# A change to a kernel

A Trainium2 kernel in Tile. Each change is traced through the code before it is run; then its result is given, and at the end why.

## The inputs

From the reference program:

~~~python
D_MODEL = 2048
BATCH = 1
SEQ = 256
DEPTH = 2
N_MIXERS = 2
N_CONV_LAYERS = (DEPTH + 1) // 2
N_SB_LAYERS = DEPTH // 2
N_HEADS = 16
HEAD_DIM = D_MODEL // N_HEADS
CONV_WIDTH = 31
FFN_CONV_WIDTH = 3
D_FF = 5632
BLOCK_Q = 128
RMS_EPS = 1e-6
LN_EPS = 1e-5
kernel_name = "hybrid_conformer_stickbreaking_convffn_adaln"
_drawn_inputs = setup_inputs
def setup_inputs(seed: int = 0) -> dict:
    key = jax.random.key(seed)
    ks = jax.random.split(key, 24)
    D, F = D_MODEL, D_FF
    nrm = jax.random.normal
    f32 = jnp.float32
    return {
        'x': nrm(ks[0], (BATCH, SEQ, D), f32),
        'c': nrm(ks[1], (BATCH, D), f32),
        'mix_norm_g': 1.0 + 0.01 * nrm(ks[2], (DEPTH, D), f32),
        'mix_mod_w': nrm(ks[3], (DEPTH, D, 3 * D), f32) * (0.5 * D ** -0.5),
        'mix_mod_b': 0.01 * nrm(ks[4], (DEPTH, 3 * D), f32),
        'cv_pw1_w': nrm(ks[5], (N_CONV_LAYERS, D, 2 * D), f32) * D ** -0.5,
        'cv_pw1_b': 0.01 * nrm(ks[6], (N_CONV_LAYERS, 2 * D), f32),
        'cv_dw_w': nrm(ks[7], (N_CONV_LAYERS, CONV_WIDTH, D), f32) * CONV_WIDTH ** -0.5,
        'cv_dw_b': 0.01 * nrm(ks[8], (N_CONV_LAYERS, D), f32),
        'cv_ln_g': 1.0 + 0.01 * nrm(ks[9], (N_CONV_LAYERS, D), f32),
        'cv_ln_b': 0.01 * nrm(ks[10], (N_CONV_LAYERS, D), f32),
        'cv_pw2_w': nrm(ks[11], (N_CONV_LAYERS, D, D), f32) * D ** -0.5,
        'cv_pw2_b': 0.01 * nrm(ks[12], (N_CONV_LAYERS, D), f32),
        'sb_qkv_w': nrm(ks[13], (N_SB_LAYERS, D, 3 * D), f32) * D ** -0.5,
        'sb_o_w': nrm(ks[14], (N_SB_LAYERS, D, D), f32) * D ** -0.5,
        'ffn_norm_g': 1.0 + 0.01 * nrm(ks[15], (DEPTH, D), f32),
        'ffn_mod_w': nrm(ks[16], (DEPTH, D, 3 * D), f32) * (0.5 * D ** -0.5),
        'ffn_mod_b': 0.01 * nrm(ks[17], (DEPTH, 3 * D), f32),
        'ffn_up_w': nrm(ks[18], (DEPTH, D, 2 * F), f32) * D ** -0.5,
        'ffn_dw_w': nrm(ks[19], (DEPTH, FFN_CONV_WIDTH, 2 * F), f32) * FFN_CONV_WIDTH ** -0.5,
        'ffn_dw_b': 0.01 * nrm(ks[20], (DEPTH, 2 * F), f32),
        'ffn_down_w': nrm(ks[21], (DEPTH, F, D), f32) * F ** -0.5,
        'final_norm_g': 1.0 + 0.01 * nrm(ks[22], (D,), f32),
    }
def setup_inputs(seed=0):
    import zlib
    import numpy as np
    out = dict(_drawn_inputs(seed))
    spreads = {}
    factors = {'mix_norm_g': 8.0,
     'mix_mod_b': 5.209,
     'cv_pw1_b': 8.0,
     'cv_dw_b': 8.0,
     'cv_ln_g': 8.0,
     'cv_ln_b': 21.606,
     'cv_pw2_b': 8.0,
     'ffn_norm_g': 8.0,
     'ffn_mod_b': 5.09,
     'ffn_dw_b': 8.0,
     'final_norm_g': 32.481}
    for name, (base, spread) in spreads.items():
        noise = np.random.default_rng([zlib.crc32(name.encode()), seed]).standard_normal(out[name].shape)
        drawn = base * np.exp(spread * noise) if base else spread * noise
        out[name] = __import__('jax').numpy.asarray(drawn.astype(out[name].dtype))
    for name, factor in factors.items():
        out[name] = (out[name] * factor).astype(out[name].dtype)
    return out
~~~

## The kernel

This version passes the check below. Parts that the changes do not touch are left out, as marked.

~~~python
import math
from contextlib import ExitStack
import numpy as np
import concourse.bass as bass
import concourse.tile as tile
from concourse import mybir
from concourse._compat import with_exitstack
F32 = mybir.dt.float32
F32R = mybir.dt.float32r
AF = mybir.ActivationFunctionType
ALU = mybir.AluOpType
PSUM = bass.MemoryType.PSUM
P = 128
PB = 8
PW = PB * P
RMS_EPS = 1e-6
LN_EPS = 1e-5
FIRST = 4
STAGGER = 2
POOL_TAPS = 12
POOL_TAPS = (11, 12)
PRODUCTS = 16
HEAD = 16
UBUFS = 9
M0 = 8
MOD_AHEAD = 2
ROWS = 2
RATES = {"pw2": (0.7, 0.0), "up": (0.25, 0.25), "down": (0.4, 0.0), "qk": (0.3, 0.0), "v": (0.3, 0.0),
         "o": (0.3, 0.0), "up00a": (0.0, 0.0), "qk0a": (0.0, 0.0)}
PRIORITY = 100
def plan(nbs, kts, first, stagger=4):
    seq = []
    if first > 1:
        head, nbs = nbs[:first], nbs[first:]
        s = min(stagger, len(kts) // 2)
        seq += [(n, k) for k in kts[:len(kts) - s] for n in head]
        seq += [(n, k) for n in head for k in kts[len(kts) - s:]]
    return seq + [(n, k) for n in nbs for k in kts]
class Cfg:
    def __init__(self, D, T, H, F, CW, FW):
        self.D, self.T, self.H, self.F, self.CW, self.FW = D, T, H, F, CW, FW
        KD = self.KD = D // P
        KF = self.KF = F // P
        self.GH = 4
        self.rows0 = min(ROWS, KD // 4)
        def columns(items):
            cols, n = {}, 0
            for name, k in items:
                cols[name] = (n, n + k)
                n += k
            return cols, n
        items = []
        items += [("mix_g1", KD), ("mix_b1", 3 * KD)]
# ... lines 54 to 78 left out
        GH = self.GH
# ... lines 80 to 93 left out
def hybrid_trunk(ctx: ExitStack, tc: tile.TileContext, cfg: Cfg, io: dict):
    nc = tc.nc
    D, T, H = cfg.D, cfg.T, cfg.H
    KD, KF, CW, FW = cfg.KD, cfg.KF, cfg.CW, cfg.FW
    NT = T // P
    SC = 1.0 / math.sqrt(D // H)
    const = ctx.enter_context(tc.tile_pool(name="const", bufs=1))
    xpool = ctx.enter_context(tc.tile_pool(name="xpool", bufs=1))
    hpool = ctx.enter_context(tc.tile_pool(name="hpool", bufs=1))
    raw_pool = ctx.enter_context(tc.tile_pool(name="raw", bufs=6))
    w_pool = ctx.enter_context(tc.tile_pool(name="wsplit", bufs=4))
    tmp = ctx.enter_context(tc.tile_pool(name="tmp", bufs=2))
    mpool = ctx.enter_context(tc.tile_pool(name="mpool", bufs=3))
    acc = ctx.enter_context(tc.tile_pool(name="acc", bufs=5, space=PSUM))
    aux = ctx.enter_context(tc.tile_pool(name="aux", bufs=1, space=PSUM))
    def psum_acc():
        return acc.tile([P, 512], F32, name="ps")
    def psum_a():
        return aux.tile([P, 512], F32, name="auxa")
    def psum_b():
        return aux.tile([P, 512], F32, name="auxb", bufs=2)
    def t256(name="t", bufs=6):
        return tmp.tile([P, T], F32, name=name, bufs=bufs)
    xall = xpool.tile([P, KD * T], F32, name="x")
    xs = [xall[:, k * T:(k + 1) * T] for k in range(KD)]
    csr = const.tile([P, D], F32, name="csr")
    par = const.tile([P, cfg.ncols], F32, name="par")
    cst = const.tile([P, P + 16], F32, name="cst")
    tri = cst[:, 0:P]
    sel = cst[:, P:P + 16]
    ones_d = const.tile([P, P], F32, name="ones_d")
    nc.vector.memset(ones_d, 1.0 / D)
    ones = const.tile([P, P], F32, name="ones")
    nc.vector.memset(ones, 1.0)
    eps_r = const.tile([P, 1], F32, name="eps_r")
    nc.vector.memset(eps_r, RMS_EPS)
    eps_l = const.tile([P, 1], F32, name="eps_l")
    nc.vector.memset(eps_l, LN_EPS)
    one_c = const.tile([P, 1], F32, name="one_c")
    nc.vector.memset(one_c, 1.0)
    cpar = {}
    def pc(name, i0=0, n=None):
        if name in cfg.ccols:
            t, (a, b) = cpar["t"], cfg.ccols[name]
        else:
            t, (a, b) = par, cfg.cols[name]
        return t[:, a:b] if n is None else t[:, a + i0:a + i0 + n]
    side = []
    fill = []
    pace = {"rate": 0.0, "credit": 0.0, "side": 0.0, "steps": 0.0, "heads": 2}
    def advance(gens, k):
        for g in list(gens[:k]):
            if next(g, "end") == "end":
                gens.remove(g)
    def tick():
        pace["steps"] += pace["side"]
        while pace["steps"] >= 1.0:
            pace["steps"] -= 1.0
            advance(side, pace["heads"])
        pace["credit"] += pace["rate"]
        while pace["credit"] >= 1.0:
            pace["credit"] -= 1.0
            advance(fill, 1)
    def in_order(n0):
        last = {}
        for ins in list(nc.cur_bb.bb.instructions)[n0:]:
            if ins.engine in last:
                tc.add_manual_dep(ins, last[ins.engine].name,
                                  mybir.DependencyInfo(mybir.DependencyClass.NoSync, mybir.DependencyReason.DATA),
                                  reason="in_order")
            if ins.engine in (nc.tensor.engine, nc.vector.engine, nc.scalar.engine, nc.gpsimd.engine):
                last[ins.engine] = ins
    def drain(gens):
        while gens:
            advance(gens, 1)
    stream = [(name, i) for name in cfg.order for i in range(-(-len(cfg.plans[name]) // PB))]
    raws, parts = [], []
    look = {"at": 0, "load": 1, "split": 1}
    def load(src, dst):
        tc.keep_in_program_order(nc.sync.dma_start(dst, src))
    def load_next():
        name, i = stream[len(raws)]
        blocks = cfg.plans[name][i * PB:(i + 1) * PB]
        n = len(blocks) * P
        v = raw_pool.tile([P, PW], F32, name="raw")
        load(io["w_" + name][i, :, :n], v[:, :n])
        raws.append((blocks, v, n))
    def split_next():
        blocks, v, n = raws[len(parts)]
        if stream[len(parts)][0] == "pw1":
            parts.append((blocks, v, None))
            return
        wh = w_pool.tile([P, PW], F32R, name="wh")
        wl = w_pool.tile([P, PW], F32R, name="wl")
        nc.scalar.copy(wh[:, :n], v[:, :n])
        nc.vector.tensor_tensor(wl[:, :n], v[:, :n], wh[:, :n].bitcast(F32), op=ALU.subtract)
        parts.append((blocks, wh, wl))
    def pieces(name):
        for i in range(-(-len(cfg.plans[name]) // PB)):
            at = look["at"]
            assert stream[at] == (name, i)
            look["at"] += 1
            while len(raws) < min(len(stream), at + 1 + look["load"]):
                load_next()
            while len(parts) < min(len(stream), at + 1 + look["split"]):
                split_next()
            yield parts[at]
    def set_rate(name):
        for stem, rate in RATES.items():
            if name.startswith(stem):
                pace["rate"], pace["credit"] = rate
    def gemm(name, xh, xl, done, after=None, width=None, halves=0):
        set_rate(name)
        left, ps, paired = {}, {}, []
        for nb, _ in cfg.plans[name]:
            left[nb] = left.get(nb, 0) + 1
        for blocks, wh, wl in pieces(name):
            for b, (nb, kt) in enumerate(blocks):
                first = nb not in ps
                if first and len(ps) < halves:
                    first = not paired
                    bank = psum_acc() if first else paired.pop()
                    ps[nb] = bank[:, 0:T] if first else bank[:, T:2 * T]
                    if first:
                        paired.append(bank)
                elif first:
                    ps[nb] = psum_acc()[:, :width or T]
                o = ps[nb]
                left[nb] -= 1
                c = slice(b * P, (b + 1) * P)
                nc.tensor.matmul(o, wh[:, c], xh[kt], start=first, stop=False, skip_group_check=halves > 0)
                nc.tensor.matmul(o, wh[:, c], xl[kt], start=False, stop=False, skip_group_check=halves > 0)
                nc.tensor.matmul(o, wl[:, c], xh[kt], start=False, stop=left[nb] == 0, skip_group_check=halves > 0)
                if left[nb] == 0:
                    with tc.high_priority(offset=PRIORITY):
                        done(nb, ps[nb])
            (after or tick)()
    modv = {m: const.tile([P, 3 * KD], F32, name=f"v_{m}") for m in ("mix0", "ffn0", "mix1", "ffn1")}
    mt_at = {"mix0": list(range(2 * KD)), "ffn0": list(range(4 * cfg.rows0, KD)) + list(range(2 * KD, 3 * KD))}
    mr_at = {"mix0": list(range(2 * KD // 4, 3 * KD // 4)),
             "ffn0": list(range(cfg.rows0)) + list(range(KD // 4, 2 * KD // 4))}
    bname = {"mix0": "mix_b0", "ffn0": "ffn_b0", "mix1": "mix_b1", "ffn1": "ffn_b1"}
    gname = {"mix0": "mix_g0", "ffn0": "ffn_g0", "mix1": "mix_g1", "ffn1": "ffn_g1"}
    macc = const.tile([P, 3 * KD], F32, name="macc")
    moda, have = {}, set()
    def mod_load(m, nb):
        v = mpool.tile([P, D], F32, name="mraw")
        load(io["mt_" + m][mt_at[m].index(nb) if m in mt_at else nb], v)
        return v
    def mod_reduce(m, nb, v):
        nc.vector.tensor_tensor_reduce(out=v, in0=v, in1=csr, scale=1.0, scalar=0.0, op0=ALU.mult, op1=ALU.add,
                                       accum_out=macc[:, nb:nb + 1])
    def mod_sum(m, nb, n):
        nc.vector.tensor_tensor(modv[m][:, nb:nb + n], macc[:, nb:nb + n], pc(bname[m], nb, n), op=ALU.add)
    def mod_scale(m, k0, n):
        if m not in moda:
            moda[m] = const.tile([P, KD], F32, name="a_" + m)
        nc.vector.scalar_tensor_tensor(moda[m][:, k0:k0 + n], modv[m][:, KD + k0:KD + k0 + n], 1.0,
                                       pc(gname[m], k0, n), op0=ALU.add, op1=ALU.mult)
    def mod_part(m, part, first=0):
        ahead = []
        for nb in range(part * KD + first, (part + 1) * KD):
            ahead.append((nb, mod_load(m, nb)))
            if len(ahead) > 1:
                mod_reduce(m, *ahead.pop(0))
            yield
        mod_reduce(m, *ahead.pop(0))
        mod_sum(m, part * KD + first, KD - first)
        if part == 1:
            mod_scale(m, 0, KD)
        have.add((m, part))
        yield
    def need(m, *parts):
        while not all((m, p) in have for p in parts):
            advance(fill, 1)
    def gate(m, nb):
        return modv[m][:, 2 * KD + nb:2 * KD + nb + 1]
    def h_tiles(i):
        return [hpool.tile([P, T + 2], F32R, name=f"{n}{i}") for n in ("hh", "hl")]
    def split_act(t, hh, hl, bias=None):
        if bias is None:
            nc.scalar.copy(hh, t)
            nc.vector.tensor_tensor(hl, t, hh.bitcast(F32), op=ALU.subtract)
        else:
            nc.scalar.activation(hh, t, AF.Identity, bias=bias)
            nc.vector.scalar_tensor_tensor(hl, t, bias, hh.bitcast(F32), op0=ALU.add, op1=ALU.subtract)
    class Rms:
        def __init__(self):
            self.n = 0
            self.sum = tmp.tile([P, T], F32, name="sumsq", bufs=1)
        def add(self, x, engine=nc.gpsimd):
            sq = self.sum if self.n == 0 else t256()
            nc.scalar.activation(sq, x, AF.Square)
            self.n += 1
            self.last = sq
            if 1 < self.n < KD:
                engine.tensor_tensor(self.sum, self.sum, sq, op=ALU.add)
        def rstd(self):
            ps = psum_b()
            nc.tensor.matmul(ps[:, :T], ones_d, self.sum, start=True, stop=False)
            nc.tensor.matmul(ps[:, :T], ones_d, self.last, start=False, stop=True)
            return rstd_of(ps, eps_r)
    def act_tables(name):
        tc.keep_in_program_order(nc.scalar.preload_act_table_set(name))
    def rstd_of(ps, eps):
        std = t256()
        nc.scalar.activation(std, ps[:, :T], AF.Sqrt, bias=eps)
        rs = tmp.tile([P, T], F32, name="rstd", bufs=1)
        nc.vector.reciprocal(rs, std)
        return rs
    def modulate_tile(m, kt, rs, pool=False):
        t = t256()
        hh, hl = [v[:, :T] for v in h_tiles(kt)]
        a, b = moda[m][:, kt:kt + 1], modv[m][:, kt:kt + 1]
        if pool:
            nc.gpsimd.tensor_tensor(t, xs[kt], rs, op=ALU.mult)
            nc.scalar.activation(t, t, AF.Identity, bias=b, scale=a)
            split_act(t, hh, hl)
        else:
            nc.vector.scalar_tensor_tensor(t, xs[kt], a, rs, op0=ALU.mult, op1=ALU.mult)
            split_act(t, hh, hl, bias=b)
        return hh, hl
    class Entry:
        def __init__(self, m):
            self.m, self.rms, self.raw, self.h = m, Rms(), {}, {}
            self.rs, self.shifted = None, 0
        def add(self, kt):
            need(self.m, 1)
            self.rms.add(xs[kt])
            a = moda[self.m][:, kt:kt + 1]
            hh, hl = h_tiles(kt)
            nc.scalar.activation(hh[:, :T], xs[kt], AF.Copy, scale=a)
            nc.vector.scalar_tensor_tensor(hl[:, :T], xs[kt], a, hh[:, :T].bitcast(F32), op0=ALU.mult, op1=ALU.subtract)
            self.raw[kt] = hh, hl
            if (self.m, 0) in have:
                self.shift()
        def shift(self):
            for kt in range(self.shifted, len(self.raw)):
                hh, hl = self.raw[kt]
                b = modv[self.m][:, kt:kt + 2]
                nc.scalar.copy(hh[:, T:], b)
                nc.vector.tensor_tensor(hl[:, T:], b, hh[:, T:].bitcast(F32), op=ALU.subtract)
            self.shifted = len(self.raw)
        def product(self, name, done, table=None):
# ... lines 338 to 353 left out
            def scaled(nb, ps):
                b = tmp.tile([P, 2], F32, name="bcol", bufs=4)
                t = t256()
                nc.vector.tensor_copy(b, ps[:, T:T + 2])
                nc.vector.tensor_tensor(t, ps[:, :T], self.rs, op=ALU.mult)
                nc.scalar.activation(t, t, AF.Identity, bias=b[:, 0:1])
                done(nb, t)
            gemm(name, [self.raw[k][0] for k in range(KD)], [self.raw[k][1] for k in range(KD)], scaled, after=after,
                 width=T + 2)
            return [self.h[k][0] for k in range(KD)], [self.h[k][1] for k in range(KD)]
    with ExitStack() as cv:
        cpool = cv.enter_context(tc.tile_pool(name="conv", bufs=1))
        early = ExitStack()
        cpool2 = early.enter_context(tc.tile_pool(name="conv2", bufs=1))
        cpar["t"] = cpool.tile([P, cfg.nccols], F32, name="cpar")
        crow = mpool.tile([P, D], F32, name="mraw")
# ... lines 370 to 374 left out
        for kt in range(KD):
            rms.add(xs[kt], nc.vector)
        for k in range(0, D, 512):
            ps = psum_acc()
            nc.tensor.matmul(ps, ones[0:1, :], crow[0:1, k:k + 512], start=True, stop=True)
            nc.scalar.activation(csr[:, k:k + 512], ps, AF.Silu)
        rs = rms.rstd()
        cs = cpool.tile([P, KD], F32, name="cs")
        nc.scalar.activation(cs, pc("c"), AF.Silu)
        hot = cpool.tile([P, KD, 63], F32, name="hot")
        nc.vector.memset(hot, 0.0)
        nc.vector.tensor_copy(hot[:, :, 31:32], cs.unsqueeze(2))
        rows_of = [("mix0", 2 * KD // 4, KD // 4), ("ffn0", KD // 4, KD // 4), ("ffn0", 0, cfg.rows0)]
        row_chunks = [(m, c0 + i, k0) for m, c0, n in rows_of for i in range(n) for k0 in range(0, KD, 4)]
        row_tiles = []
        def row_tile():
            while row_chunks and len(row_tiles) < 1 + MOD_AHEAD:
                m, c, k0 = row_chunks.pop(0)
                v = mpool.tile([P, 4 * 512], F32, name="mraw")
                load(io["mr_" + m][mr_at[m].index(c), :, k0 * 512:(k0 + 4) * 512], v)
                row_tiles.append(v)
            return row_tiles.pop(0)
        def mod_rows(m, c0, n):
            ps = psum_a()
            for i in range(n):
                for k0 in range(0, KD, 4):
                    v = row_tile()
                    first, last = i == 0 and k0 == 0, i == n - 1 and k0 + 4 >= KD
                    for g in range(4):
                        nc.tensor.matmul(ps[32 * g:32 * g + 32, :], hot[:, k0 + g, 31 - i:63 - i],
                                         v[:, g * 512:(g + 1) * 512], start=first, stop=last,
                                         tile_position=(0, 32 * g))
                    yield
            rows = cpool.tile([P, 512], F32, name="rows")
            nc.scalar.copy(rows, ps)
            yield
            ps2 = psum_a()
            for b in range(4):
                nc.tensor.matmul(ps2[:, b * n:(b + 1) * n], rows[:, b * P:(b + 1) * P], sel[:, :n],
                                 start=True, stop=True)
            o = modv[m][:, c0 * 4:(c0 + n) * 4].rearrange("p (c b) -> p b c", b=4)
            bias = pc(bname[m], c0 * 4, n * 4).rearrange("p (c b) -> p b c", b=4)
            nc.vector.tensor_tensor(o, ps2[:, :4 * n].rearrange("p (b c) -> p b c", b=4), bias, op=ALU.add)
        def mods0():
            yield from mod_rows(*rows_of[0])
            nc.vector.tensor_tensor(gb, modv["mix0"][:, 2 * KD:3 * KD], pc("pw2_b"), op=ALU.mult)
            have.add(("mix0", 2))
            yield
            yield from mod_rows(*rows_of[1])
            mod_scale("ffn0", 0, KD)
            have.add(("ffn0", 1))
            yield
            yield from mod_rows(*rows_of[2])
            yield from mod_part("ffn0", 0, 4 * cfg.rows0)
        gb = cpool.tile([P, KD], F32, name="gb")
        ready = {"k": 0}
        ys = [cpool.tile([P, T], F32, name=f"y{j}") for j in range(KD)]
        for kt in range(KD):
            nc.gpsimd.tensor_tensor(ys[kt], xs[kt], rs, op=ALU.mult)
        hf = [hpool.tile([P, T + 2], F32R, name=f"hh{kt}")[:, :T].bitcast(F32) for kt in range(KD)]
        act_tables("sigmoid_and_others")
        def start_tile():
            kt = ready["k"]
            if kt == KD:
                return
            for nb in (KD + kt, kt):
                mod_reduce("mix0", nb, mod_load("mix0", nb))
                mod_sum("mix0", nb, 1)
            mod_scale("mix0", kt, 1)
            nc.scalar.activation(hf[kt], ys[kt], AF.Identity, bias=modv["mix0"][:, kt:kt + 1],
                                 scale=moda["mix0"][:, kt:kt + 1])
            ready["k"] += 1
        PADW = CW - 1
        us = [cpool2.tile([P, PADW + T], F32, name=f"u{i}") for i in range(UBUFS)]
        for u in us:
            nc.gpsimd.memset(u[:, :PADW], 0.0)
        m1 = cpool2.tile([P, T], F32, name="m1")
        dm = cpool.tile([P, T], F32, name="dm")
        banks, left = {}, {}
        homes = [psum_b, psum_acc, psum_b, psum_a] + [psum_acc] * 4
        def pw1_piece(piece):
            blocks, w, _ = piece
            for b, (nb, kt) in enumerate(blocks):
                j = nb % KD
                first = j not in banks
                if first:
                    banks[j], left[j] = (homes.pop(0) if homes else psum_acc)(), 2 * KD
                left[j] -= 1
                nc.tensor.matmul(banks[j][:, nb // KD * T:(nb // KD + 1) * T], w[:, b * P:(b + 1) * P], hf[kt],
                                 start=first, stop=left[j] == 0, skip_group_check=True)
        def gate_act(j):
            sg = t256()
            nc.scalar.activation(sg, banks[j][:, T:2 * T], AF.Sigmoid, bias=pc("pw1_b", j + KD, 1))
            return sg
        def gate_mul(j, sg):
            nc.vector.scalar_tensor_tensor(us[j % UBUFS][:, PADW:], banks.pop(j)[:, :T], pc("pw1_b", j, 1), sg,
                                           op0=ALU.add, op1=ALU.mult)
        tap = lambda j, k: pc("cdw", j * CW + k, 1)
        conv_ps = {}
        def conv_first(j):
            conv_ps[j] = psum_b()[:, :T]
            nc.scalar.activation(conv_ps[j], us[j % UBUFS][:, PADW:], AF.Identity, bias=pc("cdb", j, 1),
                                 scale=tap(j, PADW))
        def conv_tap(j, k):
            nc.vector.scalar_tensor_tensor(conv_ps[j], us[j % UBUFS][:, k:k + T], tap(j, k), conv_ps[j],
                                           op0=ALU.mult, op1=ALU.add)
        prods = {}
        def conv_prod(j, i):
            pr = hpool.tile([P, T + 2], F32R, name=f"hl{(sum(prods.values())) % PRODUCTS}")[:, :T].bitcast(F32)
            prods[j] = prods.get(j, 0) + 1
            nc.scalar.activation(pr, us[j % UBUFS][:, i:i + T], AF.Copy, scale=tap(j, i))
            return pr
        def conv_sum(j):
            nc.vector.tensor_tensor(ys[j], ys[j], conv_ps.pop(j), op=ALU.add)
        st = {}
        def y_sum(j):
            if j in (0, M0):
                st["b"] = psum_acc()
            nc.tensor.matmul(st["b"][:, :T], ones_d, ys[j], start=j in (0, M0), stop=j in (M0 - 1, KD - 1))
        def first_mean():
            nc.scalar.activation(m1, st["b"][:, :T], AF.Copy, scale=KD / M0)
            nc.vector.tensor_tensor(dm, st["b"][:, :T], m1, op=ALU.subtract)
            st["sq"] = psum_acc()
        def y_centre(j):
            nc.vector.tensor_tensor(ys[j], ys[j], m1, op=ALU.subtract)
        def y_square(j):
            sq = t256()
            nc.scalar.activation(sq, ys[j], AF.Square)
            return sq
        def y_square_sum(j, sq):
            nc.tensor.matmul(st["sq"][:, :T], ones_d, sq, start=j == 0, stop=j == KD - 1)
        start_tile()
        pw1 = pieces("pw1")
        for i in range(KD * HEAD // PB):
            pw1_piece(next(pw1))
            if (i + 1) % (HEAD // PB) == 0:
                start_tile()
        fill.append(mods0())
        look["load"], look["split"] = 5, 3
        load(io["params"], par)
        load(io["consts"], cst)
        here = len(nc.cur_bb.bb.instructions)
        NH = HEAD // 2
        gates_at = {}
        for i in range(NH, KD):
            gates_at.setdefault(min(2 * (i - NH) + 2, i - 1), []).append(i)
        centred, squares, squared = 0, [], []
        sgs = {j: gate_act(j) for j in range(2)}
        for j in range(2):
            gate_mul(j, sgs.pop(j))
        conv_first(0)
        for _ in range(4):
            pw1_piece(next(pw1))
        for c in range(KD):
            np_ = POOL_TAPS[c > M0]
            nd = PADW - np_
            late = gates_at.get(c, [])
            if c == M0 + 1:
                first_mean()
            squared, squares = [(j, y_square(j)) for j in squares], []
            prev = None
            made = 0
            for s in range(nd):
                conv_tap(c, np_ + s)
                while made < min(np_, (s + 1) * np_ // (nd - 4) + 1):
                    pr = conv_prod(c, made)
                    if made == 1:
                        nc.gpsimd.tensor_tensor(ys[c], prev, pr, op=ALU.add)
                    elif made > 1:
                        nc.gpsimd.tensor_tensor(ys[c], ys[c], pr, op=ALU.add)
                    prev = pr
                    made += 1
                if c == 0 and s % 2 == 1 and 2 + s // 2 < NH:
                    j = 2 + s // 2
                    gate_mul(j, gate_act(j))
                if c < KD - 2 and s in (0, nd // 2):
                    pw1_piece(next(pw1))
                if s == 2 or s == nd // 2 + 2 and c % 2 == 0:
                    advance(fill, 1)
                if s == 10 and c > 0:
                    conv_sum(c - 1)
                if s == 12:
                    for j in late:
                        sgs[j] = gate_act(j)
                if s == 15:
                    for j in late:
                        gate_mul(j, sgs.pop(j))
                if s == (16 if c + 1 in late else 11) and c + 1 < KD:
                    conv_first(c + 1)
                if s in (12, 14, 16) and c > M0 and centred < c:
                    y_centre(centred)
                    squares.append(centred)
                    centred += 1
            if c > 0:
                y_sum(c - 1)
            for j, sq in squared:
                y_square_sum(j, sq)
        squared = [(j, y_square(j)) for j in squares]
        conv_sum(KD - 1)
        for j in range(centred, KD):
            y_centre(j)
            squared.append((j, y_square(j)))
        for j, sq in squared[:-1]:
            y_square_sum(j, sq)
        y_sum(KD - 1)
        y_square_sum(*squared[-1])
        act_tables("sqrt_and_others")
        in_order(here)
        for _ in range(8):
            advance(fill, 1)
        nc.vector.tensor_tensor(dm, dm, st["b"][:, :T], op=ALU.add)
        var = t256()
        nc.scalar.activation(var, dm, AF.Square)
        nc.vector.tensor_tensor(var, st["sq"][:, :T], var, op=ALU.subtract)
        rs = rstd_of(var, eps_l)
        act_tables("silu_and_others")
        nc.vector.tensor_tensor(dm, dm, rs, op=ALU.mult)
        early.close()
        zpool = cv.enter_context(tc.tile_pool(name="z", bufs=1))
        zs = []
        for j in range(KD):
            t = t256()
            nc.gpsimd.tensor_tensor(t, ys[j], rs, op=ALU.mult)
            nc.vector.tensor_tensor(t, t, dm, op=ALU.subtract)
            nc.scalar.activation(t, t, AF.Silu, bias=pc("ln_b", j, 1), scale=pc("ln_g", j, 1))
            zs.append([zpool.tile([P, T], F32R, name=f"{n}{j}") for n in ("zh", "zl")])
            split_act(t, *zs[j])
        entry = Entry("ffn0")
        def pw2_done(nb, ps):
            need("mix0", 2)
            t = t256()
            nc.scalar.activation(t, ps[:, :T], AF.Identity, bias=gb[:, nb:nb + 1], scale=gate("mix0", nb))
            nc.vector.tensor_tensor(xs[nb], xs[nb], t, op=ALU.add)
            entry.add(nb)
        act_tables("sqrt_and_others")
        gemm("pw2", [z[0] for z in zs], [z[1] for z in zs], pw2_done, halves=8)
        drain(fill)
    def ffn(i, entry, out):
        m = f"ffn{i}"
        NG = KF // 2 + 1
        with ExitStack() as fs:
            gpool = fs.enter_context(tc.tile_pool(name=f"g{i}", bufs=1))
            gh, gl = [None] * KF, [None] * KF
            pend = {}
            def conv3(ps, nb):
                y = t256()
                w = lambda k: pc(f"fdw{i}", nb * FW + k, 1)
                nc.scalar.activation(y, ps[:, :T], AF.Identity, bias=pc(f"fdb{i}", nb, 1), scale=w(FW - 1))
                for k in range(FW - 1):
                    s = FW - 1 - k
                    nc.vector.scalar_tensor_tensor(y[:, s:], ps[:, :T - s], w(k), y[:, s:],
                                                   op0=ALU.mult, op1=ALU.add)
                return y
            def up_done(nb, ps):
                pend[nb] = conv3(ps, nb)
                j = nb % KF
                if not (j in pend and j + KF in pend):
                    return
                yg, yv = pend.pop(j), pend.pop(j + KF)
                s = t256()
                nc.scalar.activation(s, yg, AF.Silu)
                nc.vector.tensor_tensor(s, s, yv, op=ALU.mult)
                gh[j] = gpool.tile([P, T], F32R, name=f"gh{j % NG}")
                gl[j] = gpool.tile([P, T], F32R, name=f"gl{j % NG}")
                nc.scalar.copy(gh[j], s)
                nc.vector.tensor_tensor(gl[j], s, gh[j].bitcast(F32), op=ALU.subtract)
            def down_done(h):
                def done(nb, ps):
                    nc.vector.scalar_tensor_tensor(xs[nb], ps[:, :T], gate(m, nb), xs[nb],
                                                   op0=ALU.mult, op1=ALU.add)
                    if h == 1 and i == 0:
                        out.add(nb)
                    elif h == 1:
                        out.add(xs[nb])
                        nc.scalar.activation(xs[nb], xs[nb], AF.Copy, scale=pc("fin_g", nb, 1))
                return done
            hh, hl = entry.product(f"up{i}0a", up_done)
            gemm(f"up{i}0b", hh, hl, up_done)
            gemm(f"up{i}1a", hh, hl, up_done)
            need(m, 2)
            gemm(f"down{i}0", gh, gl, down_done(0))
            gemm(f"up{i}1b", hh, hl, up_done)
            act_tables("sqrt_and_others")
            gemm(f"down{i}1", gh, gl, down_done(1))
    def mods1():
        yield from mod_part("ffn0", 2)
        for m, part in (("mix1", 1), ("mix1", 0), ("mix1", 2), ("ffn1", 1), ("ffn1", 0), ("ffn1", 2)):
            yield from mod_part(m, part)
    fill.append(mods1())
    entry1 = Entry("mix1")
    ffn(0, entry, entry1)
    pace["side"] = 1.0
    with ExitStack() as at:
        apool = at.enter_context(tc.tile_pool(name="attn", bufs=1))
        t2 = at.enter_context(tc.tile_pool(name="attn2", bufs=2))
        GH = cfg.GH
        VN = GH * P
        oh, ol = [None] * H, [None] * H
        CO = T + P
        qk, vs = {}, {}
        tri_r = apool.tile([P, P], F32R, name="tri_r")
        nc.scalar.copy(tri_r, tri)
        def attention(h):
# ... lines 678 to 682 left out
            e = t2.tile([P, CO], F32, name="e", bufs=3)
            nc.scalar.activation(e, z, AF.Abs)
            nc.scalar.activation(e, e, AF.Exp, scale=-1.0)
            lg = t2.tile([P, CO], F32, name="lg")
            nc.scalar.activation(lg, e, AF.Ln, bias=one_c)
            mk = t2.tile([P, CO], F32, name="e", bufs=3)
            nc.vector.scalar_tensor_tensor(mk, z, 0.0, lg, op0=ALU.max, op1=ALU.add)
            nc.vector.scalar_tensor_tensor(lg, z, 0.0, lg, op0=ALU.min, op1=ALU.subtract)
            for c0 in (0, T):
                nc.gpsimd.affine_select(out=mk[:, c0:c0 + P], in_=mk[:, c0:c0 + P], pattern=[[1, P]],
                                        compare_op=ALU.is_gt, fill=0.0, base=0, channel_multiplier=-1)
            mh = t2.tile([P, CO], F32R, name="mh", bufs=1)
            ml = t2.tile([P, CO], F32R, name="ml", bufs=1)
            yield
            nc.scalar.copy(mh, mk)
            nc.vector.tensor_tensor(ml, mk, mh.bitcast(F32), op=ALU.subtract)
            yield
            yield
            sp = psum_b()
            nc.tensor.matmul(sp[:, :CO], tri_r, mh, start=True, stop=False)
            nc.tensor.matmul(sp[:, :CO], tri_r, ml, start=False, stop=False)
            nc.tensor.matmul(sp[:, P:T], ones, mk[:, T:CO], start=False, stop=True)
            nc.vector.tensor_tensor(lg, lg, sp[:, :CO], op=ALU.subtract)
            a = t2.tile([P, CO], F32, name="e", bufs=3)
            nc.scalar.activation(a, lg, AF.Exp)
            for c0 in (0, T):
                nc.gpsimd.affine_select(out=a[:, c0:c0 + P], in_=a[:, c0:c0 + P], pattern=[[1, P]],
                                        compare_op=ALU.is_gt, fill=0.0, base=0, channel_multiplier=-1)
            yield
            yield
            op = psum_b()
            nc.tensor.matmul(op[:, 0:P], v[:, 0, vc:vc + P], a[:, 0:P], start=True, stop=True)
            nc.tensor.matmul(op[:, P:T], v[:, 0, vc:vc + P], a[:, P:T], start=True, stop=False)
            nc.tensor.matmul(op[:, P:T], v[:, 1, vc:vc + P], a[:, T:CO], start=False, stop=True)
            oh[h] = apool.tile([P, T], F32R, name=f"oh{h}")
            ol[h] = apool.tile([P, T], F32R, name=f"ol{h}")
            nc.scalar.copy(oh[h], op[:, :T])
            nc.vector.tensor_tensor(ol[h], op[:, :T], oh[h].bitcast(F32), op=ALU.subtract)
        def start_head(h):
            if h in qk and H + h in qk and h // GH in vs:
                side.append(attention(h))
        def qk_done(nb, ps):
            if nb < H:
                t = t2.tile([P, T], F32, name="q", bufs=2)
                nc.scalar.activation(t, ps[:, :T], AF.Copy, scale=SC)
            else:
                t = t2.tile([P, T], F32, name="k", bufs=3)
                nc.vector.tensor_copy(t, ps[:, :T])
            qk[nb] = t
            start_head(nb % H)
        def v_product(g):
# ... lines 734 to 736 left out
            KP = PB // GH
            for blocks, wh, wl in pieces(name):
                for k in range(len(blocks) // GH):
                    kt = blocks[k * GH][1]
                    w = slice(k * VN, (k + 1) * VN)
                    for t in range(NT):
                        xh, xl = hh[kt][:, t * P:(t + 1) * P], hl[kt][:, t * P:(t + 1) * P]
                        o = vps[t][:, :VN]
                        nc.tensor.matmul(o, xh, wh[:, w], start=kt == 0, stop=False)
                        nc.tensor.matmul(o, xh, wl[:, w], start=False, stop=False)
                        nc.tensor.matmul(o, xl, wh[:, w], start=False, stop=kt == KD - 1)
                tick()
            v = t2.tile([P, NT, VN], F32, name="v")
# ... lines 750 to 764 left out
        def o_done(nb, ps):
            nc.vector.scalar_tensor_tensor(xs[nb], ps[:, :T], gate("mix1", nb), xs[nb], op0=ALU.mult, op1=ALU.add)
            entry.add(nb)
# ... lines 768 to 779 left out
def _cols(v):
    return np.ascontiguousarray(np.asarray(v).reshape(-1, P).T)
def _pack(w, seq):
    K, N = w.shape
    w4 = w.reshape(K // P, P, N // P, P)
    n = -(-len(seq) // PB)
    out = np.zeros((n, P, PB, P), np.float32)
    for i, (nb, kt) in enumerate(seq):
        out[i // PB, :, i % PB] = w4[kt, :, nb]
    return out.reshape(n, P, PW)
def _rows(w, n):
    K, N = w.shape
    return np.ascontiguousarray(w.reshape(K // P, P, N // n, n).transpose(2, 1, 0, 3)).reshape(N // n, P, -1)
def layout(inp, H):
    inp = {k: np.asarray(v) for k, v in inp.items()}
    x = inp["x"][0]
    T, D = x.shape
    F = inp["ffn_down_w"].shape[1]
    CW, FW = inp["cv_dw_w"].shape[1], inp["ffn_dw_w"].shape[1]
    cfg = Cfg(D, T, H, F, CW, FW)
    KD, KF = cfg.KD, cfg.KF
    par = np.zeros((P, cfg.ncols), np.float32)
    cpar = np.zeros((P, cfg.nccols), np.float32)
    def put(name, a):
        s, e = cfg.cols[name]
        par[:, s:e] = a
    def cput(name, a):
        s, e = cfg.ccols[name]
        cpar[:, s:e] = a
# ... lines 809 to 861 left out
def build(nc, cfg, arrays):
    io = {k: nc.dram_tensor(f"in_{k}", v.shape, F32, kind="ExternalInput").ap() for k, v in arrays.items()}
    io["out"] = nc.dram_tensor("out_0", (cfg.KD // 2, P, 2 * cfg.T), F32, kind="ExternalOutput").ap()
    with tile.TileContext(nc) as tc:
        hybrid_trunk(tc, cfg, io)
def unpack(cfg, o):
    o = o.reshape(cfg.KD // 2, P, 2, cfg.T).transpose(0, 2, 1, 3).reshape(cfg.D, cfg.T)
    return np.ascontiguousarray(o.T).reshape(1, cfg.T, cfg.D)
N_HEADS = 16
def kernel(**inputs):
    import concourse.bacc as bacc
    from concourse.bass_utils import run_bass_kernel_spmd as run
    cfg, arrays = layout(inputs, N_HEADS)
    nc = bacc.Bacc("TRN2", target_bir_lowering=False, num_devices=1, dynamic_dma_scratch_size=1024)
    build(nc, cfg, arrays)
    r = run(nc, [{f"in_{k}": v for k, v in arrays.items()}], core_ids=[0])
    return unpack(cfg, r.results[0]["out_0"])
~~~

## The check

Each version is built for the chip and then run in the instruction-level simulator with its race detector on. The run must end, and the outputs must be finite and agree with the reference within bounds. A version can fail by a data race, a semaphore race, a deadlock, NaN or inf, wrong values, a read of memory that it has not written, or a refusal by the build. The simulator fills memory that was never written with NaN and refuses most reads of bytes that still belong to an earlier tile. Tile gives a tile its slot at its first write; tiles of one tag take their slots in the order in which the code first writes them, while other ready work may be reordered; a deadlock over slots is found when the kernel is built.

## Change 1, to the kernel above

~~~diff
--- before.py
+++ after.py
@@ -17,9 +17,9 @@
 LN_EPS = 1e-5
 FIRST = 4
 STAGGER = 2
-POOL_TAPS = 12
-POOL_TAPS = (11, 12)
+POOL_TAPS = 11
 PRODUCTS = 16
+SKEW = {"h": (3, 0), "z": (1, 7), "g0": (4, 4), "g1": (2, 6), "o": (0, 3)}
 HEAD = 16
 UBUFS = 9
 M0 = 8
@@ -140,7 +140,7 @@
         return t[:, a:b] if n is None else t[:, a + i0:a + i0 + n]
     side = []
     fill = []
-    pace = {"rate": 0.0, "credit": 0.0, "side": 0.0, "steps": 0.0, "heads": 2}
+    pace = {"rate": 0.0, "credit": 0.0, "side": 0.0, "steps": 0.0, "heads": 2, "fills": 1}
     def advance(gens, k):
         for g in list(gens[:k]):
             if next(g, "end") == "end":
@@ -153,7 +153,7 @@
         pace["credit"] += pace["rate"]
         while pace["credit"] >= 1.0:
             pace["credit"] -= 1.0
-            advance(fill, 1)
+            advance(fill, pace["fills"])
     def in_order(n0):
         last = {}
         for ins in list(nc.cur_bb.bb.instructions)[n0:]:
@@ -268,8 +268,13 @@
             advance(fill, 1)
     def gate(m, nb):
         return modv[m][:, 2 * KD + nb:2 * KD + nb + 1]
+    def h_tile(n, i):
+        pad = SKEW["h"][n == "hl"] if i == KD - 1 else 0
+        return hpool.tile([P, T + 8 + pad * 8], F32R, name=f"{n}{i}")[:, :T + 2]
     def h_tiles(i):
-        return [hpool.tile([P, T + 2], F32R, name=f"{n}{i}") for n in ("hh", "hl")]
+        return [h_tile(n, i) for n in ("hh", "hl")]
+    def skewed(pool, kind, low, name):
+        return pool.tile([P, T + 8 * SKEW[kind][low]], F32R, name=name)[:, :T]
     def split_act(t, hh, hl, bias=None):
         if bias is None:
             nc.scalar.copy(hh, t)
@@ -387,13 +392,13 @@
         rows_of = [("mix0", 2 * KD // 4, KD // 4), ("ffn0", KD // 4, KD // 4), ("ffn0", 0, cfg.rows0)]
         row_chunks = [(m, c0 + i, k0) for m, c0, n in rows_of for i in range(n) for k0 in range(0, KD, 4)]
         row_tiles = []
-        def row_tile():
+        def row_tile(take=True):
             while row_chunks and len(row_tiles) < 1 + MOD_AHEAD:
                 m, c, k0 = row_chunks.pop(0)
                 v = mpool.tile([P, 4 * 512], F32, name="mraw")
                 load(io["mr_" + m][mr_at[m].index(c), :, k0 * 512:(k0 + 4) * 512], v)
                 row_tiles.append(v)
-            return row_tiles.pop(0)
+            return row_tiles.pop(0) if take else None
         def mod_rows(m, c0, n):
             ps = psum_a()
             for i in range(n):
@@ -425,13 +430,12 @@
             have.add(("ffn0", 1))
             yield
             yield from mod_rows(*rows_of[2])
-            yield from mod_part("ffn0", 0, 4 * cfg.rows0)
         gb = cpool.tile([P, KD], F32, name="gb")
         ready = {"k": 0}
         ys = [cpool.tile([P, T], F32, name=f"y{j}") for j in range(KD)]
         for kt in range(KD):
             nc.gpsimd.tensor_tensor(ys[kt], xs[kt], rs, op=ALU.mult)
-        hf = [hpool.tile([P, T + 2], F32R, name=f"hh{kt}")[:, :T].bitcast(F32) for kt in range(KD)]
+        hf = [h_tile("hh", kt)[:, :T].bitcast(F32) for kt in range(KD)]
         act_tables("sigmoid_and_others")
         def start_tile():
             kt = ready["k"]
@@ -470,9 +474,11 @@
             nc.vector.scalar_tensor_tensor(us[j % UBUFS][:, PADW:], banks.pop(j)[:, :T], pc("pw1_b", j, 1), sg,
                                            op0=ALU.add, op1=ALU.mult)
         tap = lambda j, k: pc("cdw", j * CW + k, 1)
-        conv_ps = {}
+        conv_ps, conv_banks = {}, []
         def conv_first(j):
-            conv_ps[j] = psum_b()[:, :T]
+            if len(conv_banks) < 2 and j % 2 == 0:
+                conv_banks.append(psum_b())
+            conv_ps[j] = conv_banks[j // 2 % 2][:, j % 2 * T:(j % 2 + 1) * T]
             nc.scalar.activation(conv_ps[j], us[j % UBUFS][:, PADW:], AF.Identity, bias=pc("cdb", j, 1),
                                  scale=tap(j, PADW))
         def conv_tap(j, k):
@@ -480,7 +486,7 @@
                                            op0=ALU.mult, op1=ALU.add)
         prods = {}
         def conv_prod(j, i):
-            pr = hpool.tile([P, T + 2], F32R, name=f"hl{(sum(prods.values())) % PRODUCTS}")[:, :T].bitcast(F32)
+            pr = h_tile("hl", sum(prods.values()) % PRODUCTS)[:, :T].bitcast(F32)
             prods[j] = prods.get(j, 0) + 1
             nc.scalar.activation(pr, us[j % UBUFS][:, i:i + T], AF.Copy, scale=tap(j, i))
             return pr
@@ -510,11 +516,13 @@
             if (i + 1) % (HEAD // PB) == 0:
                 start_tile()
         fill.append(mods0())
+        row_tile(take=False)
         look["load"], look["split"] = 5, 3
         load(io["params"], par)
         load(io["consts"], cst)
         here = len(nc.cur_bb.bb.instructions)
         NH = HEAD // 2
+        nd = PADW - POOL_TAPS
         gates_at = {}
         for i in range(NH, KD):
             gates_at.setdefault(min(2 * (i - NH) + 2, i - 1), []).append(i)
@@ -525,18 +533,21 @@
         conv_first(0)
         for _ in range(4):
             pw1_piece(next(pw1))
-        for c in range(KD):
-            np_ = POOL_TAPS[c > M0]
-            nd = PADW - np_
+        for c in range(KD + 1):
             late = gates_at.get(c, [])
-            if c == M0 + 1:
+            if c == M0 + 2:
                 first_mean()
             squared, squares = [(j, y_square(j)) for j in squares], []
-            prev = None
+            taps = [(c, s) for s in range(nd - nd // 2)] if c < KD else []
+            if c > 0:
+                old = [(c - 1, s) for s in range(nd - nd // 2, nd)]
+                taps = [t for pair in zip(taps, old + [None]) for t in pair if t] if taps else old
             made = 0
             for s in range(nd):
-                conv_tap(c, np_ + s)
-                while made < min(np_, (s + 1) * np_ // (nd - 4) + 1):
+                if s < len(taps):
+                    j, k = taps[s]
+                    conv_tap(j, POOL_TAPS + k)
+                while c < KD and made < min(POOL_TAPS, (s + 1) * POOL_TAPS // (nd - 4) + 1):
                     pr = conv_prod(c, made)
                     if made == 1:
                         nc.gpsimd.tensor_tensor(ys[c], prev, pr, op=ALU.add)
@@ -549,10 +560,15 @@
                     gate_mul(j, gate_act(j))
                 if c < KD - 2 and s in (0, nd // 2):
                     pw1_piece(next(pw1))
-                if s == 2 or s == nd // 2 + 2 and c % 2 == 0:
+                if c < KD and (s == 2 or s == nd // 2 + 2 and c % 2 == 0):
                     advance(fill, 1)
-                if s == 10 and c > 0:
-                    conv_sum(c - 1)
+                if s == 3 and c > 1:
+                    conv_sum(c - 2)
+                    y_sum(c - 2)
+                if s in (6, 10, 14) and c > M0 + 1 and centred < c - 1:
+                    y_centre(centred)
+                    squares.append(centred)
+                    centred += 1
                 if s == 12:
                     for j in late:
                         sgs[j] = gate_act(j)
@@ -561,27 +577,21 @@
                         gate_mul(j, sgs.pop(j))
                 if s == (16 if c + 1 in late else 11) and c + 1 < KD:
                     conv_first(c + 1)
-                if s in (12, 14, 16) and c > M0 and centred < c:
-                    y_centre(centred)
-                    squares.append(centred)
-                    centred += 1
-            if c > 0:
-                y_sum(c - 1)
             for j, sq in squared:
                 y_square_sum(j, sq)
         squared = [(j, y_square(j)) for j in squares]
         conv_sum(KD - 1)
-        for j in range(centred, KD):
-            y_centre(j)
-            squared.append((j, y_square(j)))
-        for j, sq in squared[:-1]:
+        y_sum(KD - 1)
+        y_centre(KD - 1)
+        squared.append((KD - 1, y_square(KD - 1)))
+        for j, sq in squared:
             y_square_sum(j, sq)
-        y_sum(KD - 1)
-        y_square_sum(*squared[-1])
         act_tables("sqrt_and_others")
         in_order(here)
         for _ in range(8):
             advance(fill, 1)
+        fill.append(mod_part("ffn0", 0, 4 * cfg.rows0))
+        pace["fills"] = 2
         nc.vector.tensor_tensor(dm, dm, st["b"][:, :T], op=ALU.add)
         var = t256()
         nc.scalar.activation(var, dm, AF.Square)
@@ -597,7 +607,7 @@
             nc.gpsimd.tensor_tensor(t, ys[j], rs, op=ALU.mult)
             nc.vector.tensor_tensor(t, t, dm, op=ALU.subtract)
             nc.scalar.activation(t, t, AF.Silu, bias=pc("ln_b", j, 1), scale=pc("ln_g", j, 1))
-            zs.append([zpool.tile([P, T], F32R, name=f"{n}{j}") for n in ("zh", "zl")])
+            zs.append([skewed(zpool, "z", n == "zl", f"{n}{j}") for n in ("zh", "zl")])
             split_act(t, *zs[j])
         entry = Entry("ffn0")
         def pw2_done(nb, ps):
@@ -609,6 +619,7 @@
         act_tables("sqrt_and_others")
         gemm("pw2", [z[0] for z in zs], [z[1] for z in zs], pw2_done, halves=8)
         drain(fill)
+        pace["fills"] = 1
     def ffn(i, entry, out):
         m = f"ffn{i}"
         NG = KF // 2 + 1
@@ -634,8 +645,8 @@
                 s = t256()
                 nc.scalar.activation(s, yg, AF.Silu)
                 nc.vector.tensor_tensor(s, s, yv, op=ALU.mult)
-                gh[j] = gpool.tile([P, T], F32R, name=f"gh{j % NG}")
-                gl[j] = gpool.tile([P, T], F32R, name=f"gl{j % NG}")
+                gh[j] = skewed(gpool, f"g{i}", 0, f"gh{j % NG}")
+                gl[j] = skewed(gpool, f"g{i}", 1, f"gl{j % NG}")
                 nc.scalar.copy(gh[j], s)
                 nc.vector.tensor_tensor(gl[j], s, gh[j].bitcast(F32), op=ALU.subtract)
             def down_done(h):
@@ -714,8 +725,8 @@
             nc.tensor.matmul(op[:, 0:P], v[:, 0, vc:vc + P], a[:, 0:P], start=True, stop=True)
             nc.tensor.matmul(op[:, P:T], v[:, 0, vc:vc + P], a[:, P:T], start=True, stop=False)
             nc.tensor.matmul(op[:, P:T], v[:, 1, vc:vc + P], a[:, T:CO], start=False, stop=True)
-            oh[h] = apool.tile([P, T], F32R, name=f"oh{h}")
-            ol[h] = apool.tile([P, T], F32R, name=f"ol{h}")
+            oh[h] = skewed(apool, "o", 0, f"oh{h}")
+            ol[h] = skewed(apool, "o", 1, f"ol{h}")
             nc.scalar.copy(oh[h], op[:, :T])
             nc.vector.tensor_tensor(ol[h], op[:, :T], oh[h].bitcast(F32), op=ALU.subtract)
         def start_head(h):
~~~

### Trace

1. The hunks in order, without judgement.
- Constants: `POOL_TAPS = 11`; new `SKEW`.
- `pace["fills"]`, and `tick` calls `advance(fill, pace["fills"])`.
- `h_tile` and `skewed`: wider tiles of tags hh*, hl*, zh*, zl*, gh*, gl*, ol*, sliced back to T+2 or T.
- `row_tile(take=False)`: early loads on tag mraw (3 slots).
- `mods0` loses `mod_part("ffn0", 0, ...)`, which is appended to `fill` separately after eight advances, with `fills` = 2.
- `conv_first`: two persistent auxb banks, each holding two T-wide halves.
- The conv loop runs to KD+1, with half of each tile's taps delayed one trip; `conv_sum`, `y_sum`, `y_centre` and `first_mean` shift.
- The tail after the loop; the early `row_tile` call; `fills` set back to 1 after `drain(fill)`.

2. Tap counts. `nd` = 30-11 = 19, `nd // 2` = 9. Trip c emits s 0..9 of tile c and 10..18 of tile c-1. `zip(taps, old + [None])` pairs 10 with 10, giving 19 real taps, and `range(19)` issues them all. Trip 0 has 10, trip 16 has 9. Taps 11..29 go to VectorE, 30 to `conv_first`, products 0..10 to GpSimd: `(s+1)*11//15+1` reaches 11 at s=13. All 31 taps are covered.

3. Is `us` overwritten while delayed taps read it? `gate_mul(9)` fills us[0] in trip 4; tile 0's last taps are in trip 1. `gate_mul(15)` fills us[6] in trip 14; tile 6 ended in trip 7. Closed by `gates_at`.

4. Conv banks. `conv_first(0)` takes auxb after `gate_mul(0)` ended pw1 bank 0. `conv_first(2)`, in trip 1, takes the other after `gate_mul(2)` in trip 0, s=1. Tile j and j+4 share a half: `conv_first(4)` is in trip 3, `conv_sum(0)` in trip 2. ScalarE initialises one half of a bank while VectorE works on the other. The Trainium skill (PSUM) says two engines on one bank × quadrant collide even at disjoint columns; here both halves belong to one tile, and Tile orders any same-bank pair within a tensor. No conflict remains.

5. Statistics. `conv_sum(c-2)` and `y_sum(c-2)` sit at s=3; tile c-2's last taps were in trip c-1. `first_mean` at c=10 follows `y_sum(7)` in trip 9, and `y_sum(8)` opens a new bank at s=3 of trip 10. Centring in trips 10..13 covers 0..11, then 12, 13, 14 one per trip; the tail handles 15. Each `y_centre(j)` comes after `y_sum(j)`. `y_square_sum` runs j=0 to 15 once, start at 0 and stop at 15. acc banks at trip 12: pw1 tiles 13, 14, 15, `st["b"]` and `st["sq"]`, five of five, each earlier one released by an earlier instruction.

6. Wider tiles. `h_tile` gives all users of one tag the same size; slices keep T+2 or T columns, so operand shapes are unchanged. Growth is 24 bytes per h tile and up to 224 for a skewed one; the total depends on lines left out.

7. mraw slots. `row_tile` keeps two tiles loaded ahead and `mod_part` one, so a load may wait for a slot. Does anything later depend on that load before it frees a slot? `mod_reduce` of the older tile and the row matmuls use tiles already loaded, and ready work on other engines may pass the blocked load. No cycle appears.

8. Now the split generators. Who writes `modv["ffn0"]` columns 0..7? `rows0` = min(2, 4) = 2, so `rows_of[2]` = ("ffn0", 0, 2) covers 8 columns, and `mod_part("ffn0", 0, 8)` covers 8..15 only. The marker `have.add((m, part))` for ("ffn0", 0) is set by `mod_part` alone. Formerly `yield from mod_rows(*rows_of[2])` preceded it in one generator. Now the two advance side by side.

9. Position of `mods0` when `mod_part` is appended. `mod_rows` with n=4 yields 16+1 times, plus one yield after it: 18 advances for mix0 part 2, 36 at ffn0 part 1. `rows_of[2]` yields 8+1, to advance 45; its last call, the 46th, does `nc.vector.tensor_tensor(o, ...)` into columns 0..7. The conv loop advances at s=2 in 16 trips and at s=11 in 8 even trips: 24, and eight more give 32. So 14 more calls are needed.

10. Position of `mod_part`. Calls 1..8 load nb = 8..15. Call 9 leaves the loop, reduces, sums and executes `have.add(("ffn0", 0))`. With `fills` = 2, `list(gens[:2])` advances both, so the marker appears on paced advance 9 and columns 0..7 are written on paced advance 14.

11. Does an `entry.add` fall between? `RATES["pw2"]` = 0.7 per piece from 0.0. After 13 ticks credit is 9.1, so nine advances; 14 need 20 ticks. pw2 has 256 blocks, 32 pieces. The pw2 plan is in lines left out, so three forms are tried.
- Eight heads, stagger 2: 112 blocks (14 pieces) precede the first finish, which falls in piece 15 after 14 ticks.
- Eight heads, stagger 4: 96 blocks, finishes in pieces 13 to 16; those in 14 onward follow 13 ticks.
- Four heads: later outputs finish every second piece, so one finishes in piece 14.
`halves=8` points to the first two. Each has a `pw2_done` between ticks 13 and 20.

12. Could `need` close the gap? `need("mix0", 2)` was met at advance 18 and `need("ffn0", 1)` at 36, the latter being paced advance 4. Neither advances `mods0` past 45 once both are met. The gap stays open.

13. What happens there: `if (self.m, 0) in have: self.shift()`. It loops kt from 0 over `modv[self.m][:, kt:kt + 2]` and does `nc.scalar.copy(hh[:, T:], b)`. For kt=0 it reads columns 0 and 1, which no earlier instruction has written; the tensor_tensor that writes them comes later in the program, so Tile orders it after this read. `self.shifted` then prevents a second reading.

14. Consequence: `v_ffn0` is in the const pool, opened first and never reused, so those bytes are unwritten and NaN-filled. If nothing stopped the read, they would go into columns T..T+1 of hh and hl, into `ps[:, T:T + 2]` and, as the bias, into the FFN input.

15. Weighing: conv banks, taps and slots hold. The early marker makes an uninitialised read that program order fixes on every schedule. The forecast is failure by reading never-written columns of `modv["ffn0"]`.

Verdict before the run: it reads memory that it has not written, or goes out of bounds (chance of passing: 5 in 100).

### Result

The version read memory that it had not written, or went out of bounds.

~~~text
RuntimeError: Attempt to read data for sbuf tensor v_ffn0_97 (id: 16) accessed memory that's uninitialized
~~~

## Trying a fix

Steps 10 and 13 found it: the uninitialized read of `v_ffn0_97` (id: 16), the tile named `v_{m}`, is `shift` passing the early ("ffn0", 0) marker. The message gives no columns. The marker must wait for both generators, which may still advance together.

~~~diff
--- before.py
+++ after.py
@@ -251,5 +251,5 @@
         nc.vector.scalar_tensor_tensor(moda[m][:, k0:k0 + n], modv[m][:, KD + k0:KD + k0 + n], 1.0,
                                        pc(gname[m], k0, n), op0=ALU.add, op1=ALU.mult)
-    def mod_part(m, part, first=0):
+    def mod_part(m, part, first=0, after=None):
         ahead = []
         for nb in range(part * KD + first, (part + 1) * KD):
@@ -262,4 +262,6 @@
         if part == 1:
             mod_scale(m, 0, KD)
+        while after is not None and after not in have:
+            yield
         have.add((m, part))
         yield
@@ -431,4 +433,5 @@
             yield
             yield from mod_rows(*rows_of[2])
+            have.add(("ffn0", "rows"))
         gb = cpool.tile([P, KD], F32, name="gb")
         ready = {"k": 0}
@@ -591,5 +594,5 @@
         for _ in range(8):
             advance(fill, 1)
-        fill.append(mod_part("ffn0", 0, 4 * cfg.rows0))
+        fill.append(mod_part("ffn0", 0, 4 * cfg.rows0, ("ffn0", "rows")))
         pace["fills"] = 2
         nc.vector.tensor_tensor(dm, dm, st["b"][:, :T], op=ALU.add)
~~~

The marker now follows the write of columns 0..7, so every `shift` reads written columns. The wait emits no instruction and cannot spin: `advance(fill, 1)` and `drain` run `mods0` first. The marker moves to paced advance 14, before the 22 advances that 32 pieces allow. Slots and space stay as built. What remains is a fault after pw2, in the skewed tiles or the numbers, that the early stop hid. Chance of passing: 88 in 100.

The patched version passed the check.

The run confirms the cause: the version passes with the marker held until `mods0` has written its columns, though the patched version was not run on a chip. The patch cures the fault and emits no instruction of its own. Both generators still advance together; the marker gives up five paced advances, from 9 to 14.

## Why change 1 failed

The rule comes from the code: a marker in `have` may be set after all writes of its part have been traced, because Tile orders a read after earlier-traced writes and cannot wait for a later one. Before the change, the sequence inside `mods0` gave that order. On a chip the copy would take whatever bytes SBUF holds, and `self.shifted` prevents a second read (not run).

The trace in hindsight. Steps 8 to 10 and 13 decided it, and they hold.

Step 6's "24 bytes per h tile" leaves out `hh15`, which `SKEW["h"]` pads further, so that it grows by 120 bytes; nothing in the result turns on it.

Step 11's "14 need 20 ticks" is one short. The stored 0.7 lies just below 0.7, so after 20 ticks the credit is still under 1.0 and the fourteenth advance falls on tick 21; the gap is one tick longer than traced.

Step 14's "into the FFN input" is also off: `scaled` adds the bias to the up product that it hands to `done`.

Step 11 rested on guessed pw2 plans, since the plan lines are left out, and step 6 left the space total open. The message names only the tile; that holding the marker back lets the version pass shows that an early `shift` occurred. The patched version shows, in the simulator, that the conv banks, the tap split and the wider tiles build and run.

To carry over. When a generator that sets a readiness marker is taken out of a sequence and run beside its former predecessor, check that the marker still follows every write it stands for, counting advances of both.
